# A change to a kernel

A Trainium2 kernel in Tile for eight cores. Each change is traced through the code before it is run; then its result is given, and at the end why.

## The inputs

From the reference program:

~~~python
D_MODEL = 1024
BATCH = 1
SEQ = 512
DEPTH = 2
N_MIXERS = 2
N_RET = (DEPTH + 1) // 2
N_FOX = DEPTH // 2
D_PLE = 256
D_FF = 2816
EPS = 1e-6
RET_DK = 256
RET_HEADS = D_MODEL // RET_DK
RET_DV = 2 * RET_DK
RET_CHUNK = 128
ROPE_BASE = 10000.0
RET_IN = RET_HEADS * (2 * RET_DK + 2 * RET_DV)
FOX_DH = 64
FOX_HEADS = D_MODEL // FOX_DH
FOX_BLOCK = 128
FOX_IN = 3 * FOX_HEADS * FOX_DH + FOX_HEADS
kernel_name = "hybrid_retention_forgetting_attention_macaron"
_drawn_inputs = setup_float32
def setup_float32(seed: int = 0) -> dict:
    key = jax.random.key(0)
    ks = jax.random.split(key, 14)
    f32 = jnp.float32
    nrm = lambda k, shape, fan: jax.random.normal(k, shape, f32) * (fan ** -0.5)
    return {
        "x": jax.random.normal(ks[0], (BATCH, SEQ, D_MODEL), f32),
        "p": jax.random.normal(ks[1], (DEPTH, BATCH, SEQ, D_PLE), f32),
        "norm_w": 1.0 + 0.02 * jax.random.normal(ks[2], (DEPTH, 4, D_MODEL), f32),
        "ffn_w_in": nrm(ks[3], (DEPTH, 2, D_MODEL, 2 * D_FF), D_MODEL),
        "ffn_w_out": nrm(ks[4], (DEPTH, 2, D_FF, D_MODEL), D_FF),
        "ret_w_in": nrm(ks[5], (N_RET, D_MODEL, RET_IN), D_MODEL),
        "ret_gn_w": 1.0 + 0.02 * jax.random.normal(ks[6], (N_RET, RET_HEADS, RET_DV), f32),
        "ret_w_out": nrm(ks[7], (N_RET, RET_HEADS * RET_DV, D_MODEL), RET_HEADS * RET_DV),
        "fox_w_in": nrm(ks[8], (N_FOX, D_MODEL, FOX_IN), D_MODEL),
        "fox_b_f": jax.random.uniform(ks[9], (N_FOX, FOX_HEADS), f32, 1.0, 4.0),
        "fox_w_out": nrm(ks[10], (N_FOX, D_MODEL, D_MODEL), D_MODEL),
        "ple_w_proj": nrm(ks[11], (DEPTH, D_PLE, D_MODEL), D_PLE),
        "ple_w_gate": nrm(ks[12], (DEPTH, D_MODEL, D_MODEL), D_MODEL),
        "final_norm_w": 1.0 + 0.02 * jax.random.normal(ks[13], (D_MODEL,), f32),
    }
def setup_float32(seed=0):
    import zlib
    import numpy as np
    out = dict(_drawn_inputs(seed))
    spreads = {}
    factors = {}
    for name, (base, spread) in spreads.items():
        noise = np.random.default_rng([zlib.crc32(name.encode()), seed]).standard_normal(out[name].shape)
        drawn = base * np.exp(spread * noise) if base else spread * noise
        out[name] = __import__('jax').numpy.asarray(drawn.astype(out[name].dtype))
    for name, factor in factors.items():
        out[name] = (out[name] * factor).astype(out[name].dtype)
    return out
def setup_inputs():
    return {k: jnp.asarray(v).astype(jnp.bfloat16) for k, v in setup_float32(0).items()}
~~~

## The kernel

This version passes the check below. Lines that stand in the diff are not repeated here, as marked.

~~~python
import numpy as np
import ml_dtypes
import concourse.bass as bass
from concourse import mybir
F32 = mybir.dt.float32
BF = mybir.dt.bfloat16
I32 = mybir.dt.int32
AF = mybir.ActivationFunctionType
OP = mybir.AluOpType
AX = mybir.AxisListType
G = [list(range(8))]
NS = 4
T = 512 // NS
TL = T // 8
EPS = 1e-6
MAGIC = 0x5F3759DF
RK, RC1, RC2 = 0.37552075, -3.33440203, 4.99737122
LK, LC1, LC2, LC3 = -0.0762686262, -3.36864139, 6.39195848, -13.1072028
ALL = ("core_a", "core_b", "hbm")
def input_shard_spec():
    return {
        "ffn_w_out": (None, None, ALL, None),
        "ret_gn_w": (None, ("core_a", "core_b"), "hbm"),
        "ret_w_out": (None, ALL, None),
        "fox_b_f": (None, ALL),
        "fox_w_out": (None, ALL, None),
    }
def _tables():
    t = {}
    half = 128
    inv = (10000.0 ** (-np.arange(half, dtype=np.float32) / np.float32(half))).astype(np.float32)
    ang = (np.arange(512, dtype=np.float32)[None, :] * inv[:, None]).astype(np.float32)
    t["cos"] = np.cos(ang).astype(np.float32)
    sn = np.sin(ang).astype(np.float32)
    t["sin"] = np.ascontiguousarray(np.stack([sn, -sn], axis=1))
    lg = np.log1p(-np.exp2(-5.0 - np.arange(4, dtype=np.float64)))
    x = np.arange(512)[None, :] - np.arange(128)[:, None]
    dec = np.where(x[None] >= 0, np.exp(lg[:, None, None] * np.maximum(x, 0)[None]), 0.0) / 16.0
    t["dec"] = np.repeat(dec, 2, axis=0).astype(np.float32)
    t["ident"] = np.eye(128, dtype=np.float32)
    t["nmask"] = np.where(np.arange(128)[None, :] <= np.arange(128)[:, None], 0.0, -1e30).astype(np.float32)
    ep = np.zeros((128, 128), np.float32)
    rem = np.float32(EPS)
    for i in range(3):
        pc = rem.astype(ml_dtypes.bfloat16).astype(np.float32)
        ep[i] = pc
        rem = np.float32(rem - pc)
    t["eps"] = ep
    s2 = np.zeros((2, 2, 128), np.float32)
    s2[0, 0] = 1.0
# ... lines 51 to 56 stand in the diff
    tb = _tables()
    bf16 = ml_dtypes.bfloat16
    dr = {
        "cos": nc.inline_tensor(tb["cos"], name="t_cos"),
        "sin": nc.inline_tensor(tb["sin"], name="t_sin"),
        "dec": nc.inline_tensor(tb["dec"], name="t_dec"),
        "identf": nc.inline_tensor(tb["ident"], name="t_identf"),
        "identb": nc.inline_tensor(tb["ident"].astype(bf16), name="t_identb"),
        "nmask": nc.inline_tensor(tb["nmask"].astype(bf16), name="t_nmask"),
        "eps": nc.inline_tensor(tb["eps"].astype(bf16), name="t_eps"),
        "sel2": nc.inline_tensor(tb["sel2"], name="t_sel2"),
    }
    import contextlib
    es = contextlib.ExitStack()
    with es:
# ... lines 72 to 78 stand in the diff
            return wp.tile(shape, dt, name=name, bufs=bufs)
        xt = wt([128, 4, 1024], BF, "big", 2)
        xo = wt([NS * TL, 1024], BF, "xo")
        nw = wt([9, 1024], BF, "nw")
        identb = wt([128, 128], BF, "identb")
        for t in range(1):
            S.dma_start(out=xt[:, t, :], in_=ins["x"][0, 128 * t:128 * t + 128, :])
        pid = nc.sync.partition_id()
        warm = wt([128, 1], F32, "warm")
        V.memset(warm[:], 0.0)
        A.activation(warm[:], warm[:], AF.Silu)
        A.dma_start(out=identb[:], in_=dr["identb"][:])
        A.dma_start(out=nw[0:8, :], in_=ins["norm_w"].rearrange("l n d -> (l n) d"))
        A.dma_start(out=nw[8:9, :], in_=ins["final_norm_w"].rearrange("(o d) -> o d", o=1))
        W = {}
        MB = 1 << 20
        queue = []
# ... lines 96 to 115 stand in the diff
            src = ins["ffn_w_in"][l, j].rearrange("(k p) f -> p k f", p=128)
            kk = 8 // split
            for i in range(split):
                for h in range(2):
                    ld(wi[:, h, kk * i:kk * i + kk, :],
                       src[:, kk * i:kk * i + kk, bass.ds(pid * 352 + 2816 * h, 352)], 0.69 * MB / split)
            wo = wt([128, 3, 1024], BF, "wo", 2)
            for k in range(2):
                ld(wo[:, k, :], ins["ffn_w_out"][l, j, 128 * k:128 * k + 128, :], 0.25 * MB)
            ld(wo[0:96, 2, :], ins["ffn_w_out"][l, j, 256:352, :], 0.19 * MB)
            W["wi", l, j] = wi
# ... lines 127 to 133 stand in the diff
                ld(dst[s * TL:s * TL + TL, :], S_[s, bass.ds(pid, 1)].rearrange("o i d -> (o i) d"), 0)
        own(xo, ins["x"][0])
        cos = wt([128, 512], F32, "cos")
        sin = wt([128, 2, 512], F32, "sin")
        identf = wt([128, 128], F32, "identf")
        dec = wt([128, 512], F32, "dec")
        epsb = wt([128, 128], BF, "epsb")
# ... lines 141 to 147 stand in the diff
        hd = pid // 2
        wv2 = wt([128, 8, 256], BF, "wv2")
        offs = [hd * 256, hd * 256 + 1024, pid * 256 + 2048, hd * 1024 + 2304 - pid * 256, pid * 256 + 4096]
        dsts = [wr[:, :, 0, :], wr[:, :, 1, :], wr[:, :, 2, :], wv2[:], wr[:, :, 3, :]]
        for i in range(5):
            for k2 in range(2):
                ks = slice(4 * k2, 4 * k2 + 4)
                ld(dsts[i][:, ks, :], rs[:, ks, bass.ds(offs[i], 256)], 0.25 * MB)
            if i == 0:
                ld(cos[:], dr["cos"][:], 0.25 * MB)
                ld(sin[:], dr["sin"][:], 0.5 * MB)
        ld(identf[:], dr["identf"][:], 0)
        ld(dec[:], dr["dec"][bass.ds(pid, 1)].rearrange("o p f -> (o p) f"), 0.25 * MB)
        gnw = wt([128, 2], BF, "gnw")
        for i in range(2):
            ld(gnw[:, i:i + 1], ins["ret_gn_w"][0, 0, 128 * i:128 * i + 128].rearrange("(p o) -> p o", o=1), 0)
        wro = wt([128, 2, 1024], BF, "wro")
        for k in range(2):
            ld(wro[:, k, :], ins["ret_w_out"][0, 128 * k:128 * k + 128, :], 0.25 * MB)
        load_ffn(0, 1)
        def load_ple(l):
            key[0] = ("ple", l)
            wpj = wt([128, 2, 1024], BF, "wpj")
            for k in range(2):
                ld(wpj[:, k, :], ins["ple_w_proj"][l, 128 * k:128 * k + 128, :], 0.25 * MB)
            po = wt([NS * TL, 256], BF, "po")
            own(po, ins["p"][l, 0])
            key[0] = ("wg", l)
            wg = wt([128, 8, 1024], BF, "big", 2)
            src = ins["ple_w_gate"][l].rearrange("(k p) d -> p k d", p=128)
            for i in range(8):
                ld(wg[:, i, :], src[:, i, :], 0.25 * MB)
            W["wg", l] = wg
            W["wpj", l] = wpj
            W["po", l] = po
        wf = wt([128, 8, 386], BF, "wf")
        wfo = wt([128, 1024], BF, "wfo")
        bfc = wt([2, 1], BF, "bfc")
        def load_fox():
            key[0] = "fox"
            fs = ins["fox_w_in"][0].rearrange("(k p) f -> p k f", p=128)
            for i in range(3):
                ld(wf[:, :, 128 * i:128 * i + 128], fs[:, :, bass.ds(pid * 128 + 1024 * i, 128)], 0.4 * MB)
            ld(wf[:, :, 384:386], fs[:, :, bass.ds(pid * 2 + 3072, 2)], 0.1 * MB)
            ld(wfo[:], ins["fox_w_out"][0], 0.25 * MB)
            ld(bfc[:], ins["fox_b_f"].rearrange("o h -> h o"), 0)
            ld(nmask[:], dr["nmask"][:], 0.03 * MB)
            ld(sel2[:], dr["sel2"][:], 0)
        onesb = wt([128, 128], BF, "onesb")
        V.memset(onesb[:], 1.0)
        onesk = wt([128, 128], BF, "onesk")
        V.memset(onesk[:], 1.0 / 1024)
        onesr = wt([128, 128], BF, "onesr")
        V.memset(onesr[:], 1.0 / 512)
# ... lines 202 to 212 stand in the diff
        def rsqrt(out_ap, x, shape, tag):
            y = ap.tile(shape, F32, name=f"ny{tag}")
            a = ap.tile(shape, F32, name=f"na{tag}")
            V.tensor_scalar(y[:].bitcast(I32), x.bitcast(I32), -0.5, float(MAGIC), op0=OP.mult, op1=OP.add)
            V.tensor_tensor(a[:], y[:], y[:], op=OP.mult)
            V.tensor_tensor(a[:], a[:], x, op=OP.mult)
            V.scalar_tensor_tensor(a[:], a[:], RC1, a[:], op0=OP.add, op1=OP.mult)
            V.scalar_tensor_tensor(out_ap, a[:], RC2, y[:], op0=OP.add, op1=OP.mult)
        nwT = wt([128, 9, 8], F32, "nwT")
        H = [wt([128, 8, TL], F32, f"h{s}") for s in range(NS)]
        ss0 = wt([128, 4], F32, "ss0")
# ... lines 224 to 233 stand in the diff
            sl = slice(s, s + 1)
# ... lines 235 to 254 stand in the diff
                V.tensor_copy(H[s][:], ph[:, :, s * TL:s * TL + TL])
        done = set()
        gate = [None] * NS
        class X0:
            def __init__(self, s):
                self.t = x0T[s]
            def mv(self, k):
                return self.t[:, k, :]
        class XG:
            def __init__(self, t):
                self.t = t
            def mv(self, k):
                return self.t[:, :, k, :]
            def flat(self):
                c = ap.tile([128, 8, T], BF, name="xc", bufs=4)
                A.copy(c[:].rearrange("p k (r t) -> p k r t", t=TL), self.t[:].rearrange("p r k t -> p k r t"))
                self.c = c
            def st(self, k):
                return self.c[:, k, :]
        X = [X0(s) for s in range(NS)]
        def norm_a(s, idx):
            h = H[s]
            sq = ap.tile([128, 8, TL], BF, name=f"sq{s}")
            A.activation(sq[:], h[:], AF.Square)
            hw = ap.tile([128, 8, TL], F32, name=f"hw{s}")
            V.tensor_tensor(hw[:], h[:], nwT[:, idx, :].unsqueeze(2).to_broadcast([128, 8, TL]), op=OP.mult)
            return sq, hw
        def norm_b(s, sq, hw):
            ps = psS()
            P.matmul(ps[:, 0:TL], epsb[:], onesb[:, 0:TL], start=True, stop=False)
            for k in range(8):
                P.matmul(ps[:, 0:TL], onesk[:], sq[:, k, :], start=False, stop=(k == 7))
            r = ap.tile([128, TL], F32, name=f"rstd{s}")
            rsqrt(r[:], ps[:, 0:TL], [128, TL], f"s{s}")
            xn = ap.tile([128, 8, TL], BF, name=f"xn{s}")
            V.tensor_tensor(xn[:], hw[:], r[:].unsqueeze(1).to_broadcast([128, 8, TL]), op=OP.mult)
# ... lines 291 to 308 stand in the diff
            part = ap.tile([128, 8, 8, TL], BF, name=f"part{s}", bufs=1)
            pss = [psO(), psO()]
            for j0, j1 in ((0, max(1, nk - 1)), (max(1, nk - 1), nk)):
                for q in range(2):
                    for i in range(4):
                        for j in range(j0, j1):
                            w, m = kts[j]
                            P.matmul(pss[q][:, i * T:i * T + T], w(4 * q + i), m,
                                     start=(j == 0 and i == 0), stop=(j == nk - 1), skip_group_check=True)
            for q in range(2):
                dst = part[:, :, 4 * q:4 * q + 4, :].rearrange("p r k t -> p k r t")
                sv = pss[q][:].rearrange("p (k r t) -> p k r t", k=4, t=TL)
                ev = A.activation(dst, sv, AF.Copy, scale=scale)
            with tc.collective(replica_groups=G, shared_outs=[red[:]], shared_ins=[part[:]], sems=1, stream=f"s{s}") as cc:
                (r,) = cc.sems
                inc = cc.remote_dma_broadcast_einops(
                    red[:].rearrange("p k t -> p (k t)"), part[:].rearrange("p r k t -> p r (k t)"),
# ... lines 326 to 332 stand in the diff
            need(("ffn", l, j))
            wi, wo = W["wi", l, j], W["wo", l, j]
            hid = ap.tile([128, 3, T], BF, name=f"hid{s}", bufs=1)
            for m in range(3):
                mm = 128 if m < 2 else 96
                pg = psA()
                for gu in range(2):
                    for k in range(8):
                        P.matmul(pg[0:mm, gu * T:gu * T + T], wi[:, gu, k, 128 * m:128 * m + mm], X_.mv(k),
                                 start=(k == 0), stop=(k == 7))
                th = ap.tile([128, T], F32, name="th")
                if l == 0:
                    A.activation(th[0:mm, :], pg[0:mm, 0:T], AF.Silu)
                else:
                    A.activation(th[0:mm, :], pg[0:mm, 0:T], AF.Tanh, scale=0.5)
# ... lines 348 to 354 stand in the diff
                kts.append((lambda dt, m=m, mm=mm: wo[0:mm, m, 128 * dt:128 * dt + 128], hid[0:mm, m, :]))
            yield from out_proj(s, kts, 0.5 if l == 0 else 0.25)
        kT = wt([128, 2, 512], BF, "kT")
        vR = wt([128, 4, 512], BF, "vR")
        gnh = wt([128, 2], F32, "gnh")
        def ret(s):
            need("ret")
            X_ = X[s]
            c0 = s * T
            if s == 0:
                V.tensor_scalar(gnh[:], gnw[:], RK, None, op0=OP.mult)
            X_.flat()
            def rot(i, a, b):
                p1 = psA()
                for hf in range(2):
                    for k in range(8):
                        P.matmul(p1[:, hf * T:hf * T + T], wr[:, k, i, 128 * hf:128 * hf + 128], X_.mv(k),
                                 start=(k == 0), stop=(k == 7))
                pv = p1[:, 0:2 * T].rearrange("p (h t) -> p h t", t=T)
                V.tensor_tensor(a[:], pv, cos[:, c0:c0 + T].unsqueeze(1).to_broadcast([128, 2, T]), op=OP.mult)
                return V.tensor_tensor(b[:], pv, sin[:, :, c0:c0 + T], op=OP.mult)
# ... lines 376 to 388 stand in the diff
            for k in range(8):
# ... lines 390 to 396 stand in the diff
                for k in range(8):
                    P.matmul(pg[:, m * T:m * T + T], wr[:, k, 3, 128 * m:128 * m + 128], X_.mv(k),
                             start=(k == 0), stop=(k == 7))
            pgv = pg[:, 0:2 * T].rearrange("p (h t) -> p h t", t=T)
            A.activation(gs[:], pgv, AF.Silu)
            ps = psA()
            for j in range(s + 1):
                kt = s - j
                for i, (hf, qv) in enumerate(((0, qa[:, 0, :]), (0, qb[:, 1, :]), (1, qa[:, 1, :]), (1, qb[:, 0, :]))):
                    P.matmul(ps[:, j * T:j * T + T], kT[:, hf, 128 * kt:128 * kt + 128], qv,
                             start=(i == 0), stop=(i == 3))
# ... lines 408 to 414 stand in the diff
            for m in range(4):
                for j in range(s + 1):
                    P.matmul(po[:, m * T:m * T + T], vR[:, s - j, 128 * m:128 * m + 128], sT[:, j * T:j * T + T],
                             start=(j == 0), stop=(j == s))
# ... lines 419 to 437 stand in the diff
        pcs = wt([2, 512], F32, "pcs")
        bff = wt([2, 1], F32, "bff")
        def fox(s):
            need("fox")
            X_ = X[s]
            c0 = s * T
            n = T * (s + 1)
            if s == 0:
                V.tensor_copy(bff[:], bfc[:])
            qT = ap.tile([128, T], BF, name=f"fqT{s}", bufs=1)
            pz = psS()
            for k in range(8):
                P.matmul(pz[0:2, 0:T], wf[:, k, 384:386], X_.mv(k), start=(k == 0), stop=(k == 7))
            z = ap.tile([2, T], F32, name="fz", bufs=2)
            e = ap.tile([2, T], F32, name="fe", bufs=2)
            y = ap.tile([2, T], F32, name="fyl", bufs=2)
            ex = ap.tile([2, T], F32, name="fex", bufs=2)
            A.activation(e[:], pz[0:2, 0:T], AF.Abs, bias=bff[:])
            V.tensor_scalar(z[:], pz[0:2, 0:T], bff[:], 0.0, op0=OP.add, op1=OP.min)
            A.activation(e[:], e[:], AF.Exp, scale=-1.0)
            X_.flat()
            pq = psA()
            for i in range(2):
                for k in range(8):
                    P.matmul(pq[:, i * T:i * T + T], wf[:, k, 128 * i:128 * i + 128], X_.mv(k),
                             start=(k == 0), stop=(k == 7))
            V.scalar_tensor_tensor(y[:], e[:], LC1, e[:], op0=OP.add, op1=OP.mult)
            V.scalar_tensor_tensor(y[:], y[:], LC2, e[:], op0=OP.add, op1=OP.mult)
            V.scalar_tensor_tensor(y[:], y[:], LC3, e[:], op0=OP.add, op1=OP.mult)
# ... lines 467 to 473 stand in the diff
            V.scalar_tensor_tensor(ex[:], e[:], 1.0, ex[:], op0=OP.add, op1=OP.mult)
            V.scalar_tensor_tensor(y[:], y[:], LK, ex[:], op0=OP.mult, op1=OP.add)
            V.scalar_tensor_tensor(y[:], y[:], -1.0, z[:], op0=OP.add, op1=OP.subtract)
            V.tensor_tensor_scan(pcs[:, c0:c0 + T], ones2[:], y[:], 0.0 if s == 0 else pcs[:, c0 - 1:c0],
# ... lines 478 to 484 stand in the diff
                ps = psA()
                P.matmul(ps[:, 0:n], qT[hs, :], fkT[hs, 0:n], start=True, stop=False)
                P.matmul(ps[:, n - 128:n], identb[:], nmask[:], start=False, stop=False)
                P.matmul(ps[:, 0:n], sel2[:, h, :], pcs[:, 0:n], start=False, stop=True)
                mx = ap.tile([128, 1], F32, name="fmx")
                V.tensor_reduce(mx[:], ps[:, 0:n], axis=AX.X, op=OP.max, negate=True)
                pe = ap.tile([128, 512], BF, name=f"fpe{s}", bufs=2)
# ... lines 492 to 504 stand in the diff
                if h == 0:
                    A.copy(pTs[:, 0:s + 1, :], pT[:, 0:s + 1, :])
                else:
# ... lines 508 to 514 stand in the diff
                hs = slice(64 * h, 64 * h + 64)
# ... lines 516 to 522 stand in the diff
        def ple_proj(l):
# ... lines 524 to 530 stand in the diff
            pm = psS()
            for m in range(8):
                for k in range(2):
                    P.matmul(pm[:, m * NT:(m + 1) * NT], W["wpj", l][:, k, 128 * m:128 * m + 128],
                             pT[:, k, :], start=(k == 0), stop=(k == 1))
            V.tensor_scalar(pj[:].rearrange("p m t -> p (m t)"), pm[:, 0:8 * NT], 0.5, None, op0=OP.mult)
# ... lines 537 to 545 stand in the diff
                for k in range(8):
                    P.matmul(pg[:, m * TL:m * TL + TL], W["wg", l][:, k, 128 * m:128 * m + 128], xn[:, k, :],
                             start=(k == 0), stop=(k == 7))
            th = ap.tile([128, 8, TL], F32, name="pth")
# ... lines 550 to 559 stand in the diff
                cv = c[:, ks, :].rearrange("p k (r t) -> p k r t", t=TL)
                xv = X[s].t[:, :, ks, :].rearrange("p r k t -> p k r t")
                if b == 0:
                    V.tensor_copy(cv, xv)
# ... lines 564 to 570 stand in the diff
                    A.copy(fo[:, 0:512], pf[:])
# ... lines 572 to 589 stand in the diff
                elif name == "ple0":
# ... lines 591 to 597 stand in the diff
            for l in range(2):
                yield from ffn(s, l, 0)
                mark(s, f"ffn{l}0")
                yield from norm_ag(s, l * 4 + 1, (s - 1, "kv" if l == 0 else "lf"))
                yield from (ret if l == 0 else fox)(s)
                mark(s, "ret" if l == 0 else "fox")
                yield from norm_ag(s, l * 4 + 2)
                yield from ffn(s, l, 1)
                mark(s, f"ffn{l}1")
                yield from ple(s, l)
                mark(s, f"ple{l}")
                if l == 0:
                    yield from norm_ag(s, 4)
                else:
                    yield from final(s)
# ... lines 613 to 636 stand in the diff
~~~

## The check

Each version is built for the chip and then run in the instruction-level simulator with its race detector on. The run must end, and the outputs must be finite and agree with the reference within bounds. A version can fail by a data race, a semaphore race, a deadlock, NaN or inf, wrong values, a read of memory that it has not written, or a refusal by the build. The simulator fills memory that was never written with NaN and refuses most reads of bytes that still belong to an earlier tile. Tile gives a tile its slot at its first write; tiles of one tag take their slots in the order in which the code first writes them, while other ready work may be reordered; a deadlock over slots is found when the kernel is built.

## Change 1, to the kernel above

~~~diff
--- before.py
+++ after.py
@@ -51,6 +51,82 @@
     s2[1, 1] = 1.0
     t["sel2"] = s2
     return t
+class Clock:
+    def __init__(self):
+        self.free = {"PE": 0.0, "ACT": 0.0, "DVE": 0.0, "POOL": 0.0, "DMA": 0.0}
+        self.w = {}
+        self.last = {}
+        self.floor = {}
+        self.end = {}
+        self.ring = {}
+        self.got = {}
+    def t(self, tile):
+        return self.w.get(tile.name, (0.0, ""))[0]
+    def slot(self, tag, bufs, tile):
+        ring = self.ring.setdefault(tag, [])
+        if len(ring) >= bufs:
+            self.floor[tile.name] = self.last.get(ring[-bufs], 0.0)
+        ring.append(tile.name)
+        return tile
+    def op(self, eng, inst):
+        aps = [getattr(a, "bass_ap", None) for a in (*inst.ins, *inst.outs)]
+        aps = [a for a in aps if a is not None]
+        outs = [a.bass_ap for a in inst.outs if getattr(a, "bass_ap", None) is not None]
+        size = max(int(np.prod([n for _, n in a.ap[1:]])) for a in aps)
+        if eng == "PE":
+            size = max(int(np.prod([n for _, n in a.ap[1:]])) for a in outs)
+            dur = max(size / 1950.0, 0.014) * (4 if any(a.dtype == F32 for a in aps[:2]) else 1)
+        elif eng == "DVE":
+            dur = 0.065 + size / 960.0 * (0.5 if size >= 512 and all(a.dtype == BF for a in aps) else 1.0)
+        else:
+            dur = 0.04 + size * 0.0009
+        start = self.free[eng]
+        for a in aps:
+            name = a.tensor.name
+            if name in self.w:
+                at, by = self.w[name]
+                if not (eng == "PE" and by == "PE"):
+                    start = max(start, at + {"PE": 0.19, "ACT": 0.16, "DVE": 0.14}.get(by, 0.0) - (0.03 if by == eng else 0.0))
+            start = max(start, self.floor.get(name, 0.0))
+        stop = start + dur
+        self.free[eng] = stop
+        for a in aps:
+            self.last[a.tensor.name] = max(stop, self.last.get(a.tensor.name, 0.0))
+        for a in outs:
+            self.w[a.tensor.name] = (stop, eng)
+        self.end[inst.name] = stop
+    def load(self, key, nbytes, after):
+        f = self.free
+        f["DMA"] = max(f["DMA"], after) + max(nbytes, 20000) / 330000.0
+        self.got[key] = f["DMA"] + 1.5
+    def reduce_scatter(self, part, red):
+        f = self.free
+        sig = max(f["POOL"], self.t(part) + 0.16)
+        trg = max(sig + 0.72, f["DMA"] + 0.3)
+        f["POOL"] = trg + 0.06
+        f["DMA"] = max(f["DMA"], trg + 0.4) + 1.46
+        self.w[red.name] = (f["DMA"] + 1.35, "")
+    def all_gather_ready(self, xg):
+        f = self.free
+        f["POOL"] = max(f["POOL"], self.last.get(xg.name, 0.0)) + 0.1
+    def all_gather(self, xn, xg):
+        f = self.free
+        trg = max(f["POOL"] + 0.6, self.t(xn) + 0.18, f["DMA"] + 0.2)
+        f["POOL"] = trg + 0.06
+        f["DMA"] = max(f["DMA"], trg + 0.4) + 0.73
+        self.w[xg.name] = (f["DMA"] + 1.1, "")
+class Timed:
+    def __init__(self, eng, name, clock):
+        self._e, self._n, self._c = eng, name, clock
+    def __getattr__(self, attr):
+        fn = getattr(self._e, attr)
+        if attr == "dma_start":
+            return fn
+        def call(*a, **k):
+            r = fn(*a, **k)
+            self._c.op(self._n, r.ins)
+            return r
+        return call
 def kernel(tc, ins, outs):
     nc = tc.nc
     out = outs[0]
@@ -72,7 +148,8 @@
         wp = es.enter_context(tc.sbuf_pool(name="wp", bufs=1))
         ap = es.enter_context(tc.sbuf_pool(name="ap", bufs=2))
         pp = es.enter_context(tc.psum_pool(name="pp", bufs=1))
-        V, A, P, S = nc.vector, nc.scalar, nc.tensor, nc.sync
+        M = Clock()
+        V, A, P, S = Timed(nc.vector, "DVE", M), Timed(nc.scalar, "ACT", M), Timed(nc.tensor, "PE", M), nc.sync
         ET = mybir.EngineType
         es.enter_context(tc.manual_schedule(engines={ET.PE, ET.Activation, ET.DVE, ET.Pool, ET.SP}))
         def wt(shape, dt, name, bufs=1):
@@ -96,20 +173,21 @@
         key = [None]
         def ld(out, in_, nbytes):
             queue.append((out, in_, nbytes, key[0]))
+        def issue(after=None):
+            o, i, n, k = queue.pop(0)
+            ins_ = S.dma_start(out=o, in_=i)
+            if after is not None:
+                tc.add_manual_dep(ins_.ins, after.ins.name, mybir.DependencyInfo(
+                    mybir.DependencyClass.Sync, mybir.DependencyReason.DATA), reason="load pacing")
+            M.load(k, n, 2.2 if after is None else M.end[after.ins.name] + 2.2)
+            return n
         def need(k):
-            last = max((i for i, q in enumerate(queue) if q[3] == k), default=-1)
-            for _ in range(last + 1):
-                o, i, n, _k = queue.pop(0)
-                S.dma_start(out=o, in_=i)
-        def pump(budget=None, after=None):
-            while queue and (budget is None or budget > 0):
-                o, i, n, _k = queue.pop(0)
-                ins_ = S.dma_start(out=o, in_=i)
-                if after is not None:
-                    tc.add_manual_dep(ins_.ins, after.ins.name, mybir.DependencyInfo(
-                        mybir.DependencyClass.Sync, mybir.DependencyReason.DATA), reason="load pacing")
-                if budget is not None:
-                    budget -= n
+            for _ in range(max((i for i, q in enumerate(queue) if q[3] == k), default=-1) + 1):
+                issue()
+            M.free["PE"] = max(M.free["PE"], M.got.get(k, 0.0))
+        def pump(after):
+            while queue and issue(after) == 0:
+                pass
         def load_ffn(l, j, split=2):
             key[0] = ("ffn", l, j)
             wi = wt([128, 2, 8, 352], BF, "wi", 2)
@@ -127,7 +205,7 @@
             W["wo", l, j] = wo
         load_ffn(0, 0)
         for t in range(1, 4):
-            queue.insert(3 + t, (xt[:, t, :], ins["x"][0, 128 * t:128 * t + 128, :], 0, None))
+            queue.insert(3 + t, (xt[:, t, :], ins["x"][0, 128 * t:128 * t + 128, :], 0.25 * MB, ("x", t)))
         def own(dst, src):
             S_ = src.rearrange("(s c i) d -> s c i d", s=NS, i=TL)
             for s in range(NS):
@@ -141,7 +219,10 @@
         nmask = wt([128, 128], BF, "nmask")
         sel2 = wt([2, 2, 128], F32, "sel2")
         ld(epsb[:], dr["eps"][:], 0)
-        pump()
+        M.got["x", 0] = 2.6
+        M.free["DMA"] = 2.0
+        while queue:
+            issue()
         key[0] = "ret"
         wr = wt([128, 8, 4, 256], BF, "big", 2)
         rs = ins["ret_w_in"][0].rearrange("(k p) f -> p k f", p=128)
@@ -202,11 +283,11 @@
         ones2 = wt([2, T], F32, "ones2")
         V.memset(ones2[:], 1.0)
         def psA():
-            return pp.tile([128, 512], F32, name="psA", bufs=4)
+            return M.slot("psA", 4, pp.tile([128, 512], F32, name="psA", bufs=4))
         def psO():
-            return pp.tile([128, 512], F32, name="psO", bufs=2)
+            return M.slot("psO", 2, pp.tile([128, 512], F32, name="psO", bufs=2))
         def psS():
-            return pp.tile([128, 512], F32, name="psS", bufs=2)
+            return M.slot("psS", 2, pp.tile([128, 512], F32, name="psS", bufs=2))
         evac = [None]
         def tick(inst):
             evac[0] = inst
@@ -224,10 +305,12 @@
         rst0 = wt([128, 4], F32, "rst0")
         x0T = [ap.tile([128, 8, T], BF, name="xc", bufs=4) for s in range(NS)]
         def start_x(s):
-            sqj = ap.tile([128, 1024], BF, name="xa")
+            for e in ("ACT", "DVE"):
+                M.free[e] = max(M.free[e], M.got["x", s])
+            sqj = ap.tile([128, 1024], BF, name="xa", bufs=1)
             A.activation(sqj[:], xt[:, s, :], AF.Square, accum_out=ss0[:, s:s + 1])
             if s == 0:
-                pt = pp.tile([128, 8, 10], BF, name="psS", bufs=2)
+                pt = M.slot("psS", 2, pp.tile([128, 8, 10], BF, name="psS", bufs=2))
                 for k in range(8):
                     P.transpose(pt[:, k, 0:9], nw[:, 128 * k:128 * k + 128], identb[0:9, 0:9])
                 V.tensor_scalar(nwT[:], pt[:, :, 0:9].rearrange("p k n -> p n k"), RK, None, op0=OP.mult)
@@ -235,20 +318,20 @@
             x = ap.tile([128, 1], F32, name="nx0")
             V.tensor_scalar(x[:], ss0[:, sl], 1.0 / 1024, EPS, op0=OP.mult, op1=OP.add)
             rsqrt(rst0[:, sl], x[:], [128, 1], "t")
-            xn = ap.tile([128, 1024], BF, name="xa")
+            xn = ap.tile([128, 1024], BF, name="xq", bufs=3)
             V.tensor_scalar(xn[:], xt[:, s, :], rst0[:, sl], None, op0=OP.mult)
             if s > 0:
-                yield 0.0, 3.0, True
-            px = pp.tile([128, 8, 128], BF, name="psA", bufs=4)
+                yield M.t(xn), True
+            px = M.slot("psA", 4, pp.tile([128, 8, 128], BF, name="psA", bufs=4))
             for k in range(8):
                 P.transpose(px[:, k, :], xn[:, 128 * k:128 * k + 128], identb[:])
             V.tensor_tensor(x0T[s][:, 0:4, :], px[:, 0:4, :],
                             nwT[:, 0, 0:4].unsqueeze(2).to_broadcast([128, 4, 128]), op=OP.mult)
             for k in range(4, 8):
                 A.activation(x0T[s][:, k, :], px[:, k, :], AF.Copy, scale=nwT[:, 0, k:k + 1])
-            yield 0.6, 0.8, False
+            yield M.t(x0T[s]), False
         def start_h():
-            ph = pp.tile([128, 8, NS * TL], BF, name="psS", bufs=2)
+            ph = M.slot("psS", 2, pp.tile([128, 8, NS * TL], BF, name="psS", bufs=2))
             for k in range(8):
                 P.transpose(ph[:, k, :], xo[:, 128 * k:128 * k + 128], identb[0:NS * TL, 0:NS * TL])
             for s in range(NS):
@@ -291,18 +374,20 @@
             return xn
         def norm_ag(s, idx, after=None):
             sq, hw = norm_a(s, idx)
-            yield 0.0, 0.6, True
+            yield M.t(sq), True
             xg = ap.tile([128, 8, 8, TL], BF, name=f"xg{s}", bufs=1)
             with tc.collective(replica_groups=G, shared_outs=[xg[:]], sems=1, stream=f"s{s}") as cc:
+                M.all_gather_ready(xg)
                 xn = norm_b(s, sq, hw)
                 (r,) = cc.sems
+                M.all_gather(xn, xg)
                 inc = cc.remote_dma_broadcast_einops(
                     xg[:].rearrange("p r k t -> p r (k t)"), xn[:].rearrange("p k t -> p (k t)"),
                     remote_sem=r, repeat="R p f -> S p R f")
                 cc.wait_inc(r, inc, acquire=[xg[:]])
             X[s] = XG(xg)
             gate[s] = after
-            yield 0.3, 4.5, False
+            yield M.t(xg), False
         def out_proj(s, kts, scale):
             nk = len(kts)
             red = ap.tile([128, 8, TL], BF, name=f"red{s}")
@@ -326,7 +411,8 @@
                     remote_sem=r, reduce="R p S f -> S p f", op=OP.add)
                 cc.wait_inc(r, inc, acquire=[red[:]], acquire_for_writing=[part[:]])
             tick(ev)
-            yield 8 * nk * 0.066, 5.8, True
+            M.reduce_scatter(part, red)
+            yield M.t(red), True
             V.tensor_tensor(H[s][:], H[s][:], red[:], op=OP.add)
         def ffn(s, l, j):
             X_ = X[s]
@@ -348,7 +434,7 @@
                     V.scalar_tensor_tensor(th[0:mm, :], th[0:mm, :], 1.0, pg[0:mm, 0:T], op0=OP.add, op1=OP.mult)
                 ev = V.tensor_tensor(hid[0:mm, m, :], th[0:mm, :], pg[0:mm, T:2 * T], op=OP.mult)
                 tick(ev)
-                yield 1.05, 0.0, False
+                yield 0.0, False
             kts = []
             for m in range(3):
                 mm = 128 if m < 2 else 96
@@ -376,13 +462,13 @@
             qa = ap.tile([128, 2, T], BF, name=f"qa{s}", bufs=1)
             qb = ap.tile([128, 2, T], BF, name=f"qb{s}", bufs=1)
             tick(rot(0, qa, qb))
-            yield 1.05, 0.0, False
+            yield 0.0, False
             ka = ap.tile([128, 2, T], F32, name="rota")
             kb = ap.tile([128, 2, T], F32, name="rotb")
             rot(1, ka, kb)
             V.tensor_tensor(kT[:, 0, c0:c0 + T], ka[:, 0, :], kb[:, 1, :], op=OP.add)
             tick(V.tensor_tensor(kT[:, 1, c0:c0 + T], ka[:, 1, :], kb[:, 0, :], op=OP.add))
-            yield 1.05, 0.0, False
+            yield 0.0, False
             pv = psA()
             for k in range(8):
                 P.matmul(pv[:, 0:256], X_.st(k), wr[:, k, 2, :], start=(k == 0), stop=(k == 7))
@@ -390,7 +476,7 @@
                 P.matmul(pv[:, 256:512], X_.st(k), wv2[:, k, :], start=(k == 0), stop=(k == 7))
             tick(A.copy(vR[:, s, :], pv[:]))
             done.add((s, "kv"))
-            yield 2.1, 0.0, False
+            yield 0.0, False
             gs = ap.tile([128, 2, T], F32, name=f"gs{s}", bufs=1)
             pg = psA()
             for m in range(2):
@@ -408,7 +494,7 @@
             sT = ap.tile([128, 4 * T], BF, name=f"sT{s}", bufs=1)
             ev = V.tensor_tensor(sT[:, 0:T * (s + 1)], ps[:, 0:T * (s + 1)], dec[:, 0:T * (s + 1)], op=OP.mult)
             tick(ev)
-            yield 1.05 + 0.26 * (s + 1), 0.9, False
+            yield M.t(sT), False
             po = psA()
             pov = po[:].rearrange("p (h t) -> p h t", t=T)
             sq = ap.tile([128, 4, T], BF, name=f"sqo{s}", bufs=1)
@@ -419,19 +505,19 @@
             A.activation(sq[:], pov, AF.Square)
             for m in range(2):
                 V.scalar_tensor_tensor(gs[:, m, :], pov[:, m, :], gnh[:, m:m + 1], gs[:, m, :], op0=OP.mult, op1=OP.mult)
-            yield 0.26 * (s + 1), 0.8, True
+            yield M.t(sq), True
             pss = psS()
             P.matmul(pss[:, 0:1], onesb[0:3, :], epsb[0:3, 0:1], start=True, stop=False)
             for m in range(4):
                 P.matmul(pss[:, 0:1], sq[:, m, :], onesr[:, 0:1], start=False, stop=(m == 3))
             rr = ap.tile([128, 1], F32, name=f"rrr{s}", bufs=1)
             rsqrt(rr[:], pss[:, 0:1], [128, 1], "r")
-            yield 0.1, 1.2, True
+            yield M.t(rr), True
             pb = psS()
             P.matmul(pb[:, 0:T], rr[:, 0:1].to_broadcast([128, 128]), identf[:], start=True, stop=True)
             y = ap.tile([128, 2, T], BF, name=f"yT{s}", bufs=1)
             V.tensor_tensor(y[:], gs[:], pb[:, 0:T].unsqueeze(1).to_broadcast([128, 2, T]), op=OP.mult)
-            yield 0.3, 0.6, False
+            yield M.t(y), False
             yield from out_proj(s, [(lambda dt, m=m: wro[:, m, 128 * dt:128 * dt + 128], y[:, m, :]) for m in range(2)], 1.0)
         fkT = wt([128, 512], BF, "fkT")
         fv = wt([128, 4, 128], BF, "fv")
@@ -467,7 +553,7 @@
             A.activation(ex[:], y[:], AF.Exp, scale=-LK)
             V.tensor_copy(qT[:], pq[:, 0:T])
             tick(A.activation(fkT[:, c0:c0 + T], pq[:, T:2 * T], AF.Copy, scale=0.125))
-            yield 1.6, 0.0, True
+            yield max(M.t(ex), M.t(X_.c)), True
             pv = psA()
             for k in range(8):
                 P.matmul(pv[:, 0:128], X_.st(k), wf[:, k, 256:384], start=(k == 0), stop=(k == 7))
@@ -478,7 +564,7 @@
                                  op0=OP.mult, op1=OP.add)
             A.copy(fv[:, s, :], pv[:, 0:128])
             done.add((s, "lf"))
-            yield 0.53, 0.8, True
+            yield M.t(pcs), True
             pes = []
             for h in range(2):
                 hs = slice(64 * h, 64 * h + 64)
@@ -492,13 +578,13 @@
                 sm = ap.tile([128, 1], F32, name=f"fsm{s}", bufs=2)
                 A.activation(pe[:, 0:n], ps[:, 0:n], AF.Exp, bias=mx[:], accum_out=sm[:])
                 pes.append((pe, sm))
-            yield 0.3 + 0.5 * (s + 1), 1.0, True
+            yield M.t(pes[1][0]), True
             for pe, sm in pes:
                 V.reciprocal(sm[:], sm[:])
                 V.tensor_scalar(pe[:, 0:n], pe[:, 0:n], sm[:], None, op0=OP.mult)
             pts = []
             for h, (pe, sm) in enumerate(pes):
-                pT = pp.tile([128, 4, 128], BF, name="psA", bufs=4)
+                pT = M.slot("psA", 4, pp.tile([128, 4, 128], BF, name="psA", bufs=4))
                 for j in range(s + 1):
                     P.transpose(pT[:, j, :], pe[:, 128 * j:128 * j + 128], identb[:])
                 pTs = ap.tile([128, 4, 128], BF, name="fpT", bufs=4)
@@ -508,7 +594,7 @@
                     ev = V.tensor_copy(pTs[:, 0:s + 1, :], pT[:, 0:s + 1, :])
                     tick(ev)
                 pts.append(pTs)
-            yield 0.13 * (s + 1), 0.5, True
+            yield max(M.t(pts[0]), M.t(pts[1])), True
             oT = ap.tile([128, T], BF, name=f"foT{s}", bufs=1)
             po = psA()
             for h in range(2):
@@ -516,7 +602,7 @@
                 for j in range(s + 1):
                     P.matmul(po[hs, 0:128], fv[:, j, hs], pts[h][:, j, :], start=(j == 0), stop=(j == s))
             V.tensor_copy(oT[:], po[:, 0:128])
-            yield 0.13 * (s + 1), 0.4, True
+            yield M.t(oT), True
             yield from out_proj(s, [(lambda dt: wfo[:, 128 * dt:128 * dt + 128], oT[:])], 1.0)
         proj = {}
         NT = NS * TL
@@ -524,7 +610,7 @@
             need(("ple", l))
             pj = wt([128, 8, NT], F32, "pj")
             pT = ap.tile([128, 2, NT], BF, name="pTs")
-            ps = pp.tile([128, 2, NT], BF, name="psS", bufs=2)
+            ps = M.slot("psS", 2, pp.tile([128, 2, NT], BF, name="psS", bufs=2))
             for k in range(2):
                 P.transpose(ps[:, k, :], W["po", l][:, 128 * k:128 * k + 128], identb[0:NT, 0:NT])
             V.tensor_copy(pT[:], ps[:])
@@ -537,9 +623,9 @@
             proj[l] = pj
         def ple(s, l):
             sq, hw = norm_a(s, l * 4 + 3)
-            yield 0.0, 0.6, True
+            yield M.t(sq), True
             xn = norm_b(s, sq, hw)
-            yield 0.3, 2.0, True
+            yield M.t(xn), True
             need(("wg", l))
             pg = psS()
             for m in range(8):
@@ -550,10 +636,10 @@
             A.activation(th[:], pg[:, 0:8 * TL].rearrange("p (m t) -> p m t", t=TL), AF.Tanh, scale=0.5)
             V.scalar_tensor_tensor(th[:], th[:], 1.0, proj[l][:, :, s * TL:s * TL + TL], op0=OP.add, op1=OP.mult)
             V.tensor_tensor(H[s][:], H[s][:], th[:], op=OP.add)
-            yield 1.8, 0.8, True
+            yield M.t(H[s]), True
         def final(s):
             yield from norm_ag(s, 8)
-            fo = ap.tile([128, 1024], BF, name="xa")
+            fo = ap.tile([128, 1024], BF, name="xa", bufs=1)
             c = ap.tile([128, 8, T], BF, name="xc", bufs=4)
             for b in range(2):
                 ks = slice(4 * b, 4 * b + 4)
@@ -564,7 +650,7 @@
                 else:
                     A.copy(cv, xv)
             for b in range(2):
-                pf = pp.tile([128, 512], BF, name="psA", bufs=4)
+                pf = M.slot("psA", 4, pp.tile([128, 512], BF, name="psA", bufs=4))
                 for k in range(4):
                     P.transpose(pf[:, 128 * k:128 * k + 128], c[:, 4 * b + k, :], identb[:])
                 if b == 0:
@@ -572,18 +658,19 @@
                 else:
                     V.tensor_copy(fo[:, 512:1024], pf[:])
                 S.dma_start(out=out[0, s * T:s * T + T, 512 * b:512 * b + 512], in_=fo[:, 512 * b:512 * b + 512])
-            yield 1.0, 0.0, False
+            yield 0.0, False
         stage = [0] * NS
         def mark(s, name):
             stage[s] += 1
             done.add((s, name))
+            if name == "ret" and 0 not in proj:
+                ple_proj(0)
             if all((q, name) in done for q in range(NS)):
                 if name == "ffn00":
                     load_ple(0)
                     load_ffn(1, 0)
                     load_fox()
                 elif name == "ret":
-                    ple_proj(0)
                     load_ple(1)
                 elif name == "ffn01":
                     load_ffn(1, 1)
@@ -591,7 +678,7 @@
                     ple_proj(1)
         def stream(s):
             if s > 0:
-                yield 0.0, 4.0 * s - 2.0, True
+                yield M.got["x", s], True
             yield from start_x(s)
             if s == 1:
                 start_h()
@@ -613,24 +700,23 @@
         gens = [stream(s) for s in range(NS)]
         ready = [0.0] * NS
         urgent = [False] * NS
-        t, last, turn = 0.0, 0, 0.0
+        last, turn = 0, 0.0
         live = set(range(NS))
         while live:
             able = [q for q in live if gate[q] is None or gate[q][0] < 0 or gate[q] in done]
-            t = max(t, min(ready[q] for q in able))
+            t = max(M.free["PE"], min(ready[q] for q in able))
             s = min((q for q in able if ready[q] <= t),
                     key=lambda q: (not urgent[q], q != last, stage[q], q))
             gate[s] = None
             if not urgent[s]:
                 last = s
             try:
-                d, lat, urgent[s] = next(gens[s])
-                t += d
-                ready[s] = t + lat
-                if lat > 4.0:
+                ready[s], urgent[s] = next(gens[s])
+                if ready[s] > t + 4.0:
                     last = -1
-                while queue and evac[0] is not None and t >= turn:
-                    pump(1, evac[0])
-                    turn = max(turn + (1.3 if t < 26.0 else 1.7), t - 4.0)
             except StopIteration:
                 live.discard(s)
+            t = M.free["PE"]
+            while queue and evac[0] is not None and t >= turn and M.free["DMA"] < t + 1.5:
+                pump(evac[0])
+                turn = max(turn + 1.3, t - 4.0)
~~~

### Trace

1. The diff, in order.
 - `Clock` and `Timed`: build-time Python only. They forward each engine call and read the returned instruction's operands.
 - `V, A, P` become wrapped engines; `S` stays `nc.sync`.
 - `issue`, `need`, `pump`: one load popped at a time; pacing dependency kept.
 - `queue.insert`: the xt pieces get the key `("x", t)` and a byte count. The first drain uses `issue()`.
 - `psA`, `psO`, `psS`: still 4 + 2 + 2 banks, now passed through `M.slot`.
 - `start_x`: `xa` goes to bufs=1; `xn` moves to the new tag `xq`, bufs=3, [128,1024] BF.
 - All yields: estimates replaced by `M.t(...)`.
 - `final`: `fo` in `xa`, bufs=1.
 - `mark`: `ple_proj(0)` moves from "all streams past ret" to "first stream past ret".
 - Scheduler loop: `t` comes from `M.free["PE"]`; pump throttled by the DMA estimate.

2. Does the wrapper change any emitted instruction? `r = fn(*a, **k)`, then `self._c.op(self._n, r.ins)`, then `return r`. Only dictionaries are written. `tick(...)` still receives the real return value, and `after.ins.name` is the name stored by `self.end[inst.name] = stop`, so `M.end[after.ins.name]` exists for every evacuation, since all come from V or A. `max(...)` in `op` needs at least one access pattern, and each call has an output tile. Whether every builder returns an object with `.ins` cannot be read here; `tick` and `pump` already use it for V and A results. Engine order can change, and so can which loads carry a pacing dependency and on which evacuation.

3. Do lookups always have a key? `stream(s)` reads `M.got["x", s]` for s = 1, 2, 3. The keys are written by `M.load(k, ...)` in `while queue: issue()`, before the generators are made; `("x", 0)` is set by hand. `need` uses `.get(k, 0.0)`. The range bound in `need` is computed once before pops, so it pops exactly through the last match.

4. Space. Tag `xa` was 2 × 2048 B; now 2048 + 3 × 2048 = 8192 B, growth 4096 B per partition. The total must be formed.
 Pool wp: big 32768, xo and nw 4096, identb 256, wi 22528, wo 12288, cos/sin/identf/dec 8704, epsb/nmask 512, sel2 1024, wv2 4096, wro 4096, wpj 4096, po 512, wf 6176, wfo 2048, ones tiles 768 + 512, nwT 288, H 2048, kT 2048, vR 4096, fkT and fv 2048, pcs 2048, pj 2048, seven small tiles at 32 B 224: 119328.
 Pool ap: xc 8192, sq 2048, hw 4096, rstd 512, xn 2048, ny/na 1024, xg 8192, part 8192, red 2048, hid 3072, th 1024, qa/qb 4096, rota/rotb 4096, gs 4096, sT 4096, sqo 4096, yT 2048, fqT 1024, fz/fe/fyl/fex 4096, fpe 8192, fpT 4096, foT 1024, pTs 512, pth 1024, small 768, xa and xq 8192: 91904.
 Sum 211232 B. The Trainium skill's SBUF page gives 224 KiB less 16 KiB of descriptor scratch, about 208 KiB = 212992 B. It fits by about 1.7 KiB; a further hidden reservation would be needed to break it.

5. Can `xq` with three slots stall? Stream 0 writes xn0 and emits its transposes in the same step, as `if s > 0: yield` skips it. Streams 1 to 3 each hold one xn across a yield: at most three live, xn3 taking the slot of xn0, whose readers are already emitted. `xa`: sqj is written by ACT only, each finished in its step. `fo` is rewritten after the prior stream's output DMA; that DMA is emitted earlier on SP, and the loads ahead of it are earlier too. No cycle.

6. PSUM slots under a new interleave: is any tile held across a yield? ret: `po` is read by `A.activation(sq...)` and `scalar_tensor_tensor` before its yield; `pss` is read by `rsqrt` before its yield; `pb` is read by `V.tensor_tensor(y...)`. fox: `pz`, `pq`, `pv`, `ps`, `pT`, `po` are likewise evacuated inside their own step. `pss` of `out_proj` is read by `ev` before the yield. Two psS tiles in `ple_proj` therefore meet only tiles whose readers are earlier in emission. Every wait points backwards.

7. Tag xc, four slots: x0T[0..3], then c of ret, fox, final. First writes of x0T: stream 0 in trip one. Streams 1 to 3 are urgent and by about t = 14 all ready, so the lowest q wins: 1, 2, 3. ret's c follows in order 0..3 through the `(s - 1, "kv")` gate; each takes a slot whose last readers, the ffn00 matmuls of that stream, are already emitted. fox is gated by "lf" in the same way. Final's c is consumed in its own step.

8. The moved `ple_proj(0)`: who wrote `W["wpj", 0]`? `load_ple(0)`, called once all four have marked "ffn00". Could stream 0 mark "ret" before stream 3 marks "ffn00"? Then the lookup raises a KeyError. By hand: the wi pieces end near 6.6, the x pieces near 9.0, wo and own near 11.4, so `need` sets PE to about 13. Each ffn costs 48 matmuls at 0.066 plus 24 × 4 output columns' share, 24 to 32 matmuls' worth being about 1.6, hence about 5 µs; four streams end near 33 and stream 3's red is ready near 37. The output part is in fact 8 × 3 = 24 matmuls, which confirms 1.6. Stream 0's ret steps are non-urgent at stage 1, and the key `(not urgent, q != last, stage, q)` prefers stage 0 streams, so ret(0) starts about when stream 3's ffn is emitted. It then needs roughly 7 µs of PE work, several latencies and a reduce-scatter of about 4, ending past 43. The margin is several microseconds, by estimate rather than by structure.

9. After it: `need(("ple", 0))` pops everything through ple 0, including wi and wo of (0, 1), whose second slots are fresh, and po and wpj, first use. `load_ple(1)`, reusing the single `wpj` and `po`, is still called only after all "ret" marks, hence after `ple_proj(0)` was emitted. `pj` is read in `ple` after that stream's "ret", so after the first. big: wg 0 takes xt's slot once every start_x is past; wg 1 takes wr's slot after every ret.

10. Loads left unpumped by the throttle: keys ("ffn", l, j), "ret", "fox", ("ple", l), ("wg", l) each have a `need` before the first read; `nmask`, `sel2`, `bfc` carry "fox"; `identf`, `dec`, `gnw`, `wro` carry "ret". No read precedes its load.

11. Scheduler ends? `able` is never empty: stream 0's gate has index below zero, and each later gate names an earlier stream's mark. `t = max(M.free["PE"], min(ready...))` always admits one. Collectives keep the same calls inside `with tc.collective`, and all cores emit one order, since nothing in the clock depends on `pid`. The acquire arguments are unchanged.

12. Weighing: the data flow and arithmetic are untouched; the risks are the 1.7 KiB of slack and the KeyError of step 8, both closing with margin on the numbers. The riskiest new access is `W["wpj", l]` in the early `ple_proj(0)`, closed by the stage term in the key and `need(("ple", l))`. The forecast is a pass.

Verdict before the run: it passes the check (chance of passing: 82 in 100).

### Result

The version passed the check.

## Why change 1 passed

A near version deadlocked:

~~~text
concourse.bass_interp.DeadlockException: Deadlock detected!
Tile xa_262 (needed by I-263, InstActivation from kernel.py::126) is waiting for a slot of tag 'xa' (without tag= or offset=, a tile's tag is its name) of pool 'ap' (bufs=2); all of that tag's slots are held by xa_247, xa_260.
If the tiles on a line above must be live at the same time, raise bufs= for their tag or give some of them another tag.
Core 0, ins I-265, InstTensorScalarPtr from kernel.py::126 deadlocked waiting for instruction I-263, InstActivation from kernel.py::126 to complete in instruction I-265
[cut]
~~~

From that version to this one:

~~~diff
--- before.py
+++ after.py
@@ -308,5 +308,5 @@
             for e in ("ACT", "DVE"):
                 M.free[e] = max(M.free[e], M.got["x", s])
-            sqj = ap.tile([128, 1024], BF, name="xa")
+            sqj = ap.tile([128, 1024], BF, name="xa", bufs=1)
             A.activation(sqj[:], xt[:, s, :], AF.Square, accum_out=ss0[:, s:s + 1])
             if s == 0:
@@ -319,5 +319,5 @@
             V.tensor_scalar(x[:], ss0[:, sl], 1.0 / 1024, EPS, op0=OP.mult, op1=OP.add)
             rsqrt(rst0[:, sl], x[:], [128, 1], "t")
-            xn = ap.tile([128, 1024], BF, name="xa")
+            xn = ap.tile([128, 1024], BF, name="xq", bufs=3)
             V.tensor_scalar(xn[:], xt[:, s, :], rst0[:, sl], None, op0=OP.mult)
             if s > 0:
@@ -640,5 +640,5 @@
         def final(s):
             yield from norm_ag(s, 8)
-            fo = ap.tile([128, 1024], BF, name="xa")
+            fo = ap.tile([128, 1024], BF, name="xa", bufs=1)
             c = ap.tile([128, 8, T], BF, name="xc", bufs=4)
             for b in range(2):
~~~

The easiest place to break was the slot count in `start_x`. Streams 1 to 3 write `xn`, stop at `yield M.t(xn), True`, and emit its transposes only after resuming. Up to three `xn` can therefore be live at once, and two of them while the last stream's `sqj` needs a slot. `xn = ap.tile([128, 1024], BF, name="xq", bufs=3)` gives them three slots of their own; `sqj`, finished in its own step, keeps a separate one-slot `xa`.

In the near version both tiles used `xa` with two slots. Its message says xa_262, needed by I-263 (an activation), waits while xa_247 and xa_260 hold both. The scalar engine runs in order, so every earlier `Square`, the only access to its `sqj`, has finished before I-263. The two holders are therefore parked `xn`, and I-263 is the `Square` of a further stream. I-265 waits for I-263, which fits the `tensor_scalar` reading `ss0`. Likely the transposes stand on the tensor queue behind stream 0's FFN work, whose evacuations are queued behind I-263 and I-265; the message does not print that link.

The kernel before the change shared `xa` as well. Likely its stagger, `4.0 * s - 2.0` with a resume 3.0 later, left at most one `xn` parked; the new yields follow load and tile times. The message shows only that both slots were held; that a slot is freed once every access of its tile is done is the framework's release rule, which the message does not print. The deadlock left no program for a chip.

The trace in hindsight. The forecast was right. Step 5 decided it: three parked `xn`, three `xq` slots, `sqj` apart. It did not name the two-slot sharing that would have deadlocked.

Step 4 recounts: 119328 + 91904 = 211232 bytes, about 1,600 below the limit of about 212,800; the build settles that it fits.

Step 1 says that all yields became `M.t(...)`; several became `yield 0.0, False`, and `stream` yields `M.got["x", s]`.

Step 8 misreads the scheduler key: "prefers stage 0 streams". `q != last` ranks before `stage[q]`, and `not urgent[q]` before both. Its "24 × 4" is corrected there to 24 output matmuls (48 + 24 = 72, about 4.75 at 0.066). It also calls stream 0's ret steps non-urgent, but the yields on `M.t(sq)` and `M.t(rr)` in `ret`, and the one in `out_proj`, are urgent. Its KeyError margin was an estimate; the pass settles that no lookup failed in this emission order. Step 12 calls the lookup closed by the stage term and `need(("ple", l))`; the stage term is no guarantee, and `need` pops nothing for a key that `load_ple` has not yet queued. Step 2 left open whether every wrapped call returns `.ins`; the pass settles it.

To carry over. When fixed pacing between interleaved generators is replaced by modelled times, count, for each tag, the tiles that can be written before a yield and still read after it, and add the short-lived tiles of other streams sharing the tag.
